# A change to a kernel

A Trainium2 kernel in Tile. Each change is traced through the code before it is run; then its result is given, and at the end why.

## The inputs

From the reference program:

~~~python
D_MODEL = 1024
BATCH = 1
SEQ = 512
DEPTH = 2
N_EVEN = (DEPTH + 1) // 2
N_ODD = DEPTH // 2
BLOCK = 128
D_FF = 2816
EPS = 1e-6
SB_HEADS = 8
SB_HEAD_DIM = 64
SB_WIDTH = SB_HEADS * SB_HEAD_DIM
SG_GROUPS = 8
SG_GROUP_DIM = 64
SG_WIDTH = SG_GROUPS * SG_GROUP_DIM
SG_CHUNK = 128
EVEN_IN = 3 * SB_WIDTH + 2 * SG_WIDTH
EVEN_MIX = SB_WIDTH + SG_WIDTH
MLA_HEADS = 16
MLA_NOPE = 64
MLA_ROPE = 32
MLA_QK = MLA_NOPE + MLA_ROPE
MLA_V = 64
MLA_Q_LORA = 512
MLA_KV_LORA = 256
MLA_IN = MLA_Q_LORA + MLA_KV_LORA + MLA_ROPE
MLA_MIX = MLA_HEADS * MLA_V
ROPE_THETA = 10000.0
MEM_TOKENS = 256
MEM_HEADS = 4
MEM_HEAD_DIM = D_MODEL // MEM_HEADS
kernel_name = 'hybrid_sb_gmlp_mla_macaron_trunk'
~~~

The reference program's inputs, by name, type and shape:

~~~text
x: float32 [1, 512, 1024]
mem: float32 [1, 256, 1024]
positions: int32 [1, 512]
ffn_pre_norm: float32 [2, 1024]
ffn_pre_w_gu: float32 [2, 1024, 5632]
ffn_pre_w_down: float32 [2, 2816, 1024]
mix_norm: float32 [2, 1024]
sbg_w_in: float32 [1, 1024, 2560]
sgu_ln_gain: float32 [1, 512]
sgu_ln_bias: float32 [1, 512]
sgu_w: float32 [1, 8, 128, 128]
sgu_b: float32 [1, 8, 128]
sbg_w_out: float32 [1, 1024, 1024]
mla_w_in: float32 [1, 1024, 800]
mla_q_lora_gain: float32 [1, 512]
mla_kv_lora_gain: float32 [1, 256]
mla_w_uq: float32 [1, 512, 1536]
mla_w_ukv: float32 [1, 256, 2048]
mla_q_gain: float32 [1, 96]
mla_k_gain: float32 [1, 96]
mla_w_out: float32 [1, 1024, 1024]
xmem_norm: float32 [2, 1024]
xmem_mem_norm: float32 [2, 1024]
xmem_wq: float32 [2, 1024, 1024]
xmem_wkv: float32 [2, 1024, 2048]
xmem_q_gain: float32 [2, 256]
xmem_k_gain: float32 [2, 256]
xmem_wo: float32 [2, 1024, 1024]
ffn_post_norm: float32 [2, 1024]
ffn_post_w_gu: float32 [2, 1024, 5632]
ffn_post_w_down: float32 [2, 2816, 1024]
~~~

## The kernel

This version passes the check below. Parts that the changes do not touch are left out, as marked.

~~~python
from contextlib import ExitStack
import concourse.bass as bass
import concourse.tile as tile
from concourse import mybir
from concourse.masks import make_identity
F32 = mybir.dt.float32
F32R = mybir.dt.float32r
I32 = mybir.dt.int32
AF = mybir.ActivationFunctionType
ALU = mybir.AluOpType
AX = mybir.AxisListType
P = 128
D = 1024
S = 512
KT = D // P
NT = S // P
FF = 2816
NFF = FF // P
EPS = 1e-6
M = 256
MT = M // P
class Trunk:
    def __init__(self, ctx, tc, a, stop=None):
# ... lines 24 to 27 left out
        self.cp = e(tc.tile_pool(name="const", bufs=1))
        self.xp = e(tc.tile_pool(name="xres", bufs=1))
        self.wr = e(tc.tile_pool(name="wraw", bufs=3))
        self.ws = e(tc.tile_pool(name="wsplit", bufs=4))
        self.hp = e(tc.tile_pool(name="hsplit", bufs=1))
        self.sp = e(tc.tile_pool(name="small", bufs=2))
        self.pA = e(tc.tile_pool(name="psA", bufs=2, space=bass.MemoryType.PSUM))
        self.constants()
    def queued(self):
        return self.tc.issue_after(self.pe.ins)
    def nm(self, s):
        self.uid += 1
        return f"{s}_{self.uid}"
    def t(self, pool, shape, tag, dt=F32, bufs=None):
        kw = {} if bufs is None else {"bufs": bufs}
        return pool.tile(shape, dt, tag=tag, name=self.nm(tag), **kw)
# ... lines 44 to 56 left out
    def split(self, hi, lo, src, eng_hi="act", eng_lo="dve"):
        nc = self.nc
        if eng_hi == "act":
            nc.scalar.copy(out=hi, in_=src)
        else:
            nc.vector.tensor_copy(out=hi, in_=src)
        e = nc.vector if eng_lo == "dve" else nc.gpsimd
        e.tensor_tensor(out=lo, in0=src, in1=hi.bitcast(F32), op=ALU.subtract)
    def gran(self, src, kt, cols, lo="pool"):
        nc = self.nc
        raw = self.t(self.wr, [P, kt * cols], "wr")
        nc.sync.dma_start(out=raw, in_=src)
        hi = self.t(self.ws, [P, kt * cols], "wh", F32R)
        lo_ = self.t(self.ws, [P, kt * cols], "wl", F32R)
        self.split(hi, lo_, raw, "act", lo)
        r = lambda z: z.rearrange("p (k c) -> p k c", k=kt)
        return r(hi), r(lo_)
    def mm3(self, out, A, B, start, stop):
        mm = self.nc.tensor.matmul
        mm(out, lhsT=A[0], rhs=B[0], start=start, stop=False, skip_group_check=True)
        mm(out, lhsT=A[0], rhs=B[1], start=False, stop=False, skip_group_check=True)
        self.pe = mm(out, lhsT=A[1], rhs=B[0], start=False, stop=stop, skip_group_check=True)
    def rsqrt(self, ssq, n, scale, eps, shape=None):
        nc, sp = self.nc, self.sp
        v = self.t(sp, [P, n], "rs_v", bufs=3)
        nc.vector.tensor_scalar(out=v, in0=ssq, scalar1=scale, scalar2=eps, op0=ALU.mult, op1=ALU.add)
        y = self.t(sp, [P, n], "rs_y", bufs=3)
        nc.vector.tensor_scalar(out=y.bitcast(I32), in0=v.bitcast(I32), scalar1=-0.5, scalar2=float(0x5F3759DF),
                                op0=ALU.mult, op1=ALU.add)
        u = self.t(sp, [P, n], "rs_u", bufs=2)
        for _ in range(3):
            nc.vector.tensor_tensor(out=u, in0=y, in1=y, op=ALU.mult)
            nc.vector.scalar_tensor_tensor(out=u, in0=u, scalar=-0.5, in1=v, op0=ALU.mult, op1=ALU.mult)
            nc.vector.scalar_tensor_tensor(out=y, in0=u, scalar=1.5, in1=y, op0=ALU.add, op1=ALU.mult)
        return y
    def prep(self, g, f):
        nc = self.nc
        if f == 0:
            self.hh, self.hl = [], []
        hh = self.t(self.hp, [P, S], f"hh{f}", F32R)
        hl = self.t(self.hp, [P, S], f"hl{f}", F32R)
        col = self.gc[:, g, f:f + 1]
        nc.scalar.activation(out=hh, in_=self.x[f], func=AF.Copy, scale=col)
        nc.vector.scalar_tensor_tensor(out=hl, in0=self.x[f], scalar=col, in1=hh.bitcast(F32),
                                       op0=ALU.mult, op1=ALU.subtract)
        self.hh.append(hh)
        self.hl.append(hl)
    def squares(self, f):
        nc = self.nc
        if f == 0:
            self.sqs = self.t(self.sp, [P, S], "sqs", bufs=1)
            nc.scalar.activation(out=self.sqs, in_=self.x[f], func=AF.Square)
        else:
            q = self.t(self.sp, [P, S], "sq", bufs=2)
            nc.scalar.activation(out=q, in_=self.x[f], func=AF.Square)
            nc.vector.tensor_tensor(out=self.sqs, in0=self.sqs, in1=q, op=ALU.add)
    def stats(self, pp, tag, bufs=None, bc=False):
        nc = self.nc
        ps = self.t(pp, [P, S], tag, bufs=bufs)
        for t in range(NT):
            nc.tensor.matmul(ps[:, t:t + 1], lhsT=self.sqs[:, t * P:(t + 1) * P], rhs=self.ones[:, 0:1],
                             start=(t == 0), stop=(t == NT - 1), skip_group_check=True)
        y = self.rsqrt(ps[:, 0:NT], NT, 1.0 / D, EPS)
        self.rc = self.t(self.sp, [P, NT], "rc", bufs=2)
        nc.vector.tensor_copy(out=self.rc, in_=y)
        if not bc:
            return
        dg = self.t(self.sp, [P, NT, P], "dg", bufs=1)
        for t in range(NT):
            nc.vector.tensor_scalar(out=dg[:, t, :], in0=self.ident, scalar1=self.rc[:, t:t + 1], scalar2=None,
                                    op0=ALU.mult)
        ps = self.t(pp, [P, S], tag, bufs=bufs)
        for t in range(NT):
            nc.tensor.matmul(ps[:, t * P:(t + 1) * P], lhsT=self.ones, rhs=dg[:, t, :],
                             start=(t == 0), stop=(t == NT - 1), skip_group_check=True)
        nc.scalar.copy(out=self.rbc, in_=ps)
    def psA(self, shape=None):
        return self.t(self.pA, shape or [P, S], "A")
    @staticmethod
    def run_all(steps):
        for _ in steps:
            pass
    def out_half(self, ps, w, src, kh, first):
        wh, wl = self.gran(w, 4, 256)
        for m in range(2):
            for k in range(4):
                c = slice(m * P, (m + 1) * P)
                self.mm3(ps[m], (wh[:, k, c], wl[:, k, c]), src[4 * kh + k], first and k == 0, not first and k == 3)
                yield
    def out_proj(self, pp, tag, w, src, order, g, begun=None):
# ... lines 147 to 160 left out
    def ffn(self, w_gu, w_dn, g_next, out=None):
        nc, tc = self.nc, self.tc
        with tc.tile_pool(name=self.nm("ffn"), bufs=1) as fp, \
                tc.tile_pool(name=self.nm("ffps"), bufs=5, space=bass.MemoryType.PSUM) as pp:
            H = NFF // 2
            for half in range(2):
# ... lines 167 to 188 left out
                for m in range(KT):
# ... lines 190 to 196 left out
                    if half == 1:
# ... lines 198 to 200 left out
                        if out is not None:
                            nc.sync.dma_start(out=out[m], in_=self.x[m])
    def tok_chunk(self, pp, tag, grans):
        ps = [self.t(pp, [P, 2, 256], tag, bufs=4) for _ in range(NT // 2)]
        for hf in range(2):
            wh, wl = self.gran(grans[hf], 4, 256)
            for k in range(4):
                kk = hf * 4 + k
                for t in range(NT):
                    c = slice(t * P, (t + 1) * P)
                    self.mm3(ps[t // 2][:, t % 2, :], (self.hh[kk][:, c], self.hl[kk][:, c]),
                             (wh[:, k, :], wl[:, k, :]), kk == 0 and t % 2 == 0, kk == KT - 1)
        return ps
    def even(self):
        nc, tc, a = self.nc, self.tc, self.a
        with ExitStack() as outer:
            op = outer.enter_context(tc.tile_pool(name="evo", bufs=1))
# ... lines 218 to 220 left out
            with tc.tile_pool(name="sgu", bufs=1) as p, \
                    tc.tile_pool(name="sgups", bufs=1, space=bass.MemoryType.PSUM) as pp:
                self.sgu(p, pp, v, og)
            with tc.tile_pool(name="sb", bufs=1) as p, \
                    tc.tile_pool(name="sbps", bufs=5, space=bass.MemoryType.PSUM) as pp:
# ... lines 226 to 230 left out
        lg = self.t(p, [P, 512], "lg")
# ... lines 232 to 243 left out
        st = self.t(p, [P, NT, 6], "bnst")
# ... lines 245 to 285 left out
    def stick(self, p, pp, v, ob, src):
        nc, a = self.nc, self.a
        AT = {1: (0, 0), 3: (0, 384), 2: (1, 0), 0: (2, 0)}
        BLK = ((1, 3), (2,), (0,))
        UW = (512, 256, 512)
        W = tuple(S - j * P for j in range(NT))
# ... lines 292 to 302 left out
        def strict(z, u):
            d = z.rearrange("p (b c) -> p b c", c=P)
            d = d[:, 0:4:3, :] if u == 0 else d[:, 0:1, :]
            nc.vector.tensor_tensor(out=d, in0=d, in1=neg[:, None, :].to_broadcast(list(d.shape)), op=ALU.add)
        def proj(qk, pr, s):
            ps = self.psA()
            wh, wl = self.gran(a["sbg_w_qk"][s * 4 + pr], KT, P, lo="dve")
# ... lines 310 to 321 left out
        qk = [[] for _ in range(4)]
        begun = {}
        def filler():
            for pr in range(1, 4):
                for s in range(2):
                    yield from proj(qk[pr], pr, s)
            for mp in range(2):
                begun[mp] = [self.psA() if mp == 0 else self.t(pp, [P, S], "z") for _ in range(2)]
                yield from self.out_half(begun[mp], a["sbg_w_out"][mp * 2 + 1], src, 1, True)
        fill = filler()
        def take(n):
            for _ in range(n):
                next(fill, None)
        def scores(h):
            q, k_ = qk[h // 2]
            r = slice(h % 2 * 64, h % 2 * 64 + 64)
            st = []
            for u in range(3):
                z = self.t(pp, [P, S], "z")
                n = UW[u]
                for i, j in enumerate(BLK[u]):
                    c = slice(j * P, (j + 1) * P)
                    o = AT[j][1]
                    self.mm3(z[:, o:o + W[j]], (k_[0][r, c], k_[1][r, c]), (q[0][r, j * P:], q[1][r, j * P:]),
                             i == 0, False)
                x1 = self.t(p, [P, n], f"t1{u}", bufs=2)
                x2 = self.t(p, [P, n], f"t2{u}", bufs=2)
                xh = self.t(p, [P, n], f"th{u}", F32R, bufs=2)
                xl = self.t(p, [P, n], f"tl{u}", F32R, bufs=2)
                z = z[:, 0:n]
                strict(z, u)
                nc.scalar.activation(out=x1, in_=z, func=AF.Abs)
                nc.scalar.activation(out=x1, in_=x1, func=AF.Exp, scale=-1.0)
                nc.scalar.activation(out=x1, in_=x1, func=AF.Ln, bias=1.0)
                nc.vector.scalar_tensor_tensor(out=x2, in0=z, scalar=0.0, in1=x1, op0=ALU.max, op1=ALU.add)
                self.split(xh, xl, x2, "dve", "dve")
                st.append((z, x2, (xh, xl)))
            return st
        def weights(st):
            for u in range(3):
                z, x2, _ = st[u]
                todo = [(j, jj) for j in BLK[u] for jj in range(j, NT)]
                for i, (j, jj) in enumerate(todo):
                    src, so = AT[jj]
                    o = AT[j][1] + (jj - j) * P
                    for e in range(2):
                        nc.tensor.matmul(z[:, o:o + W[jj]], lhsT=negU if jj == j else negO,
                                         rhs=st[src][2][e][:, so:so + W[jj]], start=False,
                                         stop=(i == len(todo) - 1 and e == 1), skip_group_check=True)
                nc.scalar.activation(out=x2, in_=z, func=AF.Exp)
        def values(h, st):
            if h % 2 == 0:
                self.av = self.t(pp, [P, S], "av", bufs=1)
            r = slice(h % 2 * 64, h % 2 * 64 + 64)
            for j in range(NT):
                u, o = AT[j]
                nc.tensor.matmul(self.av[r, j * P:], lhsT=v[:, j, h * 64:(h + 1) * 64], rhs=st[u][1][:, o:o + W[j]],
                                 start=(j == 0), stop=(j == NT - 1), skip_group_check=True)
            if h % 2 == 1:
                self.split(*ob[h // 2], self.av, "act", "dve")
        with self.tc.issue_after(self.last_act.ins):
            nc.scalar.preload_act_table_set("natural_log_exp_and_others")
        for s in range(2):
            self.run_all(proj(qk[0], 0, s))
        take(2)
        old = None
        for h in range(8):
            st = scores(h)
            take(4)
            if old is not None:
                values(h - 1, old)
            take(4)
            weights(st)
            old = st
        values(7, old)
        self.run_all(fill)
        return begun
    def rope_tables(self, p, op):
        nc, a = self.nc, self.a
        n = NT * 16
        T = lambda tag: self.t(p, [P, n], tag)
# ... lines 403 to 410 left out
        for t in range(NT):
            nc.vector.tensor_scalar(out=r[:, t * 16:(t + 1) * 16], in0=inv, scalar1=pf[:, t:t + 1], scalar2=None,
                                    op0=ALU.mult)
        ts, stt = nc.vector.tensor_scalar, nc.vector.scalar_tensor_tensor
        tmp = T("rtmp")
        def digit(out, src, unit):
            m = 1.5 * 2.0 ** 23 * unit
            ts(out=out, in0=src, scalar1=m, scalar2=None, op0=ALU.add)
            ts(out=out, in0=out, scalar1=-m, scalar2=None, op0=ALU.add)
        C = (6.283203125, -1.7814338207244873e-05, -3.4824552130885422e-09)
        k, kh, km, kl = T("rk0"), T("rkh"), T("rkm"), T("rkl")
        def sub(c, d):
            stt(out=r, in0=d, scalar=-C[c], in1=r, op0=ALU.mult, op1=ALU.add)
        ts(out=k, in0=r, scalar1=0.15915494309189535, scalar2=None, op0=ALU.mult)
        digit(kh, k, 2.0 ** 24)
        stt(out=tmp, in0=kh, scalar=-1.0, in1=k, op0=ALU.mult, op1=ALU.add)
        digit(km, tmp, 2.0 ** 12)
        stt(out=tmp, in0=km, scalar=-1.0, in1=tmp, op0=ALU.mult, op1=ALU.add)
        digit(kl, tmp, 1.0)
        for c, d in ((0, kh), (0, km), (1, kh), (0, kl), (1, km), (1, kl), (2, kh), (2, km), (2, kl)):
            sub(c, d)
        ts(out=k, in0=r, scalar1=0.15915494309189535, scalar2=None, op0=ALU.mult)
        digit(kl, k, 1.0)
        for c in range(3):
            sub(c, kl)
        ts(out=r, in0=r, scalar1=3.1415925, scalar2=-3.1415925, op0=ALU.min, op1=ALU.max)
        ab = T("rab")
        stt(out=ab, in0=r, scalar=-1.0, in1=r, op0=ALU.mult, op1=ALU.max)
        ts(out=ab, in0=ab, scalar1=-1.0, scalar2=1.5707963267948966, op0=ALU.mult, op1=ALU.add)
        sin, cos = T("rsin"), T("rcos")
        nc.scalar.activation(out=sin, in_=r, func=AF.Sin)
        nc.scalar.activation(out=cos, in_=ab, func=AF.Sin)
        out = []
        for w in range(2):
            tb = {}
            for nm, half, tri in (("c1", 0, cos), ("s2", 1, sin), ("s1", 0, sin), ("c2", 1, cos)):
                z = self.t(op, [P, NT, 16], f"rt{w}{nm}")
                for t in range(NT):
                    nc.vector.tensor_tensor(out=z[:, t, :], in0=tri[:, t * 16:(t + 1) * 16], in1=rg[:, 2 * w + half, :],
                                            op=ALU.mult)
                tb[nm] = z
            out.append(tb)
        return out
    def mla(self):
        nc, tc, a = self.nc, self.tc, self.a
        H = 16
        with ExitStack() as outer:
            op = outer.enter_context(tc.tile_pool(name="mlo", bufs=1))
            with tc.tile_pool(name="rope", bufs=1) as p:
                tq, tk = self.rope_tables(p, op)
            lg = self.t(op, [P, 6], "lorag")
            gk2 = self.t(op, [96, 2], "gqk2")
            for dst, src in ((lg, "lora_gain"), (gk2, "qk_gain")):
                nc.sync.dma_start(out=dst, in_=a[src])
            gqk = self.t(op, [96, 1], "gqk1")
            nc.vector.tensor_tensor(out=gqk, in0=gk2[:, 0:1], in1=gk2[:, 1:2], op=ALU.mult)
            neg = self.t(op, [P, P], "cneg")
            nc.gpsimd.memset(neg, 0.0)
            nc.gpsimd.affine_select(out=neg, in_=neg, pattern=[[-1, P]], compare_op=ALU.is_ge, fill=-1e30, base=0,
                                    channel_multiplier=1)
            cT = [(self.t(op, [P, S], f"ch{f}", F32R), self.t(op, [P, S], f"cl{f}", F32R)) for f in range(6)]
            krr = self.t(op, [P, NT, 32], "krr")
            skr = self.t(op, [P, NT], "skr")
            with tc.tile_pool(name="mli", bufs=1) as p, \
                    tc.tile_pool(name="mlips", bufs=4, space=bass.MemoryType.PSUM) as pp:
                self.mla_in(p, pp, cT, krr, skr, lg, tk)
            o = []
            with tc.tile_pool(name="mlal", bufs=1) as pl, tc.tile_pool(name="mla", bufs=1) as p, \
                    tc.tile_pool(name="mlaps", bufs=1, space=bass.MemoryType.PSUM) as pp:
                self.mla_attn(p, pl, pp, cT, krr, skr, gqk, neg, tq, o)
            with tc.tile_pool(name="mlops", bufs=4, space=bass.MemoryType.PSUM) as pp:
                self.out_proj(pp, "mm", a["mla_w_out"], o, (0, 1), 5)
    def lora(self, p, pp, c, n, ss, cT, lg, j0):
        nc = self.nc
        rs = self.rsqrt(ss, NT, 1.0 / n, EPS)
        for t in range(NT):
            nc.vector.tensor_scalar(out=c[:, t, :], in0=c[:, t, :], scalar1=rs[:, t:t + 1], scalar2=None, op0=ALU.mult)
        for f in range(n // P):
            ps = self.t(pp, [P, S], "tp", bufs=2)
            for t in range(NT):
                nc.tensor.transpose(out=ps[:, t * P:(t + 1) * P], in_=c[:, t, f * P:(f + 1) * P], identity=self.ident)
            hi, lo = cT[j0 + f]
            col = lg[:, j0 + f:j0 + f + 1]
            nc.scalar.activation(out=hi, in_=ps, func=AF.Copy, scale=col)
            nc.vector.scalar_tensor_tensor(out=lo, in0=ps, scalar=col, in1=hi.bitcast(F32), op0=ALU.mult,
                                           op1=ALU.subtract)
    def mla_in(self, p, pp, cT, krr, skr, lg, tk):
        nc, a = self.nc, self.a
        w = a["mla_w_inq"]
        cq = self.t(p, [P, NT, 512], "cq")
        ckv = self.t(p, [P, NT, 256], "ckv")
        kr = self.t(p, [P, NT, 32], "kr")
        scr = self.t(p, [P, 512], "lscr")
        s1 = self.t(p, [P, NT], "ls1")
        s2 = self.t(p, [P, NT], "ls2")
        ps = [self.t(pp, [P, S], "mm") for _ in range(NT)]
        for g, (k0, nk) in enumerate(((0, 3), (3, 3), (6, 2))):
            wh, wl = self.gran(a["mla_w_inkv"][:, k0 * 288:(k0 + nk) * 288], nk, 288)
            for k in range(nk):
                kk = k0 + k
                for t in range(NT):
                    cs = slice(t * P, (t + 1) * P)
                    self.mm3(ps[t][:, 0:288], (self.hh[kk][:, cs], self.hl[kk][:, cs]), (wh[:, k, :], wl[:, k, :]),
                             kk == 0, kk == KT - 1)
        self.stats(pp, "tp", 2)
        for t in range(NT):
            r = self.rc[:, t:t + 1]
            nc.scalar.activation(out=ckv[:, t, :], in_=ps[t][:, 0:256], func=AF.Copy, scale=r)
            nc.scalar.activation(out=kr[:, t, :], in_=ps[t][:, 256:288], func=AF.Copy, scale=r)
            nc.scalar.activation(out=scr[:, 0:256], in_=ckv[:, t, :], func=AF.Square, accum_out=s2[:, t:t + 1])
            nc.scalar.activation(out=scr[:, 0:32], in_=kr[:, t, :], func=AF.Square, accum_out=skr[:, t:t + 1])
        self.lora(p, pp, ckv, 256, s2, cT, lg, 4)
        tm = self.t(p, [P, NT, 16], "krt")
        for o, (x, y, op) in enumerate((("c1", "s2", ALU.subtract), ("s1", "c2", ALU.add))):
            oo = krr[:, :, o * 16:(o + 1) * 16]
            nc.vector.tensor_tensor(out=oo, in0=kr[:, :, 0:16], in1=tk[x], op=ALU.mult)
            nc.vector.tensor_tensor(out=tm, in0=kr[:, :, 16:32], in1=tk[y], op=ALU.mult)
            nc.vector.tensor_tensor(out=oo, in0=oo, in1=tm, op=op)
        for c in range(2):
            ps = self.tok_chunk(pp, "mm", [w[c * 2], w[c * 2 + 1]])
            for t in range(NT):
                nc.scalar.activation(out=cq[:, t, c * 256:(c + 1) * 256], in_=ps[t // 2][:, t % 2, :], func=AF.Copy,
                                     scale=self.rc[:, t:t + 1])
        for t in range(NT):
            nc.scalar.activation(out=scr, in_=cq[:, t, :], func=AF.Square, accum_out=s1[:, t:t + 1])
        self.lora(p, pp, cq, 512, s1, cT, lg, 0)
    def mla_attn(self, p, pl, pp, cT, krr, skr, gqk, neg, tq, o):
        nc, a = self.nc, self.a
        G = 4
        LEAD1, LEAD2, STEP = 5.2, 6, 3.2
        KENG = nc.vector
        tt, ts = nc.vector.tensor_tensor, nc.vector.tensor_scalar
        def norms(st, w0, w1):
            ss = st["ss"]
            if w0 == 0:
                tt(out=ss[:, 0], in0=ss[:, 0], in1=skr[:, :, None].to_broadcast([P, NT, G]), op=ALU.add)
            y = self.rsqrt(ss[:, w0:w1].rearrange("p w t g -> p (w t g)"), (w1 - w0) * NT * G, 1.0 / 96, EPS)
            return y.rearrange("p (w t g) -> p w t g", t=NT, g=G)
        def qscale(st, y):
            st["s"] = self.t(p, [P, NT, G], "sqr", bufs=2)
            ts(out=st["s"], in0=y, scalar1=96 ** -0.5, scalar2=None, op0=ALU.mult)
        def knorm(st, y, eng):
            st["ks"] = ks = self.t(p, [P, NT, G, 96], "ks", bufs=2)
            by = lambda d: y[:, :, :, None].to_broadcast([P, NT, G, d])
            eng.tensor_tensor(out=ks[:, :, :, 0:64], in0=st["kn"], in1=by(64), op=ALU.mult)
            eng.tensor_tensor(out=ks[:, :, :, 64:96], in0=krr[:, :, None, :].to_broadcast([P, NT, G, 32]), in1=by(32),
                              op=ALU.mult)
        def proj_kv(st, g, t):
            if t == 0:
                st["wkv"] = self.gran(a["mla_w_ukv"][g], 2, 512)
                st["v"] = self.t(p, [P, NT, G, 64], "vs", bufs=3)
                st["kn"] = self.t(p, [P, NT, G, 64], "kn", bufs=1)
                if g == 0:
                    st["ss"] = self.t(p, [P, 2, NT, G], "ssqk", bufs=2)
            cs = slice(t * P, (t + 1) * P)
            ps = self.psA()
            wh, wl = st["wkv"]
            for k in range(2):
                self.mm3(ps, (cT[4 + k][0][:, cs], cT[4 + k][1][:, cs]), (wh[:, k, :], wl[:, k, :]), k == 0, k == 1)
            z = ps.rearrange("p (g d) -> p g d", g=G)
            nc.scalar.copy(out=st["kn"][:, t], in_=z[:, :, 0:64])
            nc.scalar.copy(out=st["v"][:, t], in_=z[:, :, 64:128])
            s2 = self.t(p, [P, G, 64], "prk", bufs=1)
            nc.scalar.activation(out=s2, in_=z[:, :, 0:64], func=AF.Square)
            nc.vector.tensor_reduce(out=st["ss"][:, 0, t, :], in_=s2, axis=AX.X, op=ALU.add)
            if t < NT - 1:
                return
            if g == 0:
                knorm(st, norms(st, 0, 1)[:, 0], nc.vector)
            else:
                y = norms(st, 0, 2)
                qscale(st, y[:, 1])
                knorm(st, y[:, 0], KENG)
        def proj_q(st, g, t):
            if t == 0:
                st["wq"] = [self.gran(a["mla_w_uq"][2 * g + i], 2, 384) for i in range(2)]
                st["qs"] = self.t(p, [P, NT, G, 96], "qs", bufs=2)
                if g > 0:
                    st["ss"] = self.t(p, [P, 2, NT, G], "ssqk", bufs=2)
            cs = slice(t * P, (t + 1) * P)
            qs = st["qs"]
            ps = self.t(pp, [P, S], "lg", bufs=3) if g == 0 else self.psA()
            for k in range(4):
                wh, wl = st["wq"][k // 2]
                self.mm3(ps[:, 0:384], (cT[k][0][:, cs], cT[k][1][:, cs]), (wh[:, k % 2, :], wl[:, k % 2, :]),
                         k == 0, k == 3)
            nc.scalar.copy(out=qs[:, t].rearrange("p g d -> p (g d)"), in_=ps[:, 0:384])
            s1 = self.t(p, [P, G, 96], "prs", bufs=1)
            nc.scalar.activation(out=s1.rearrange("p g d -> p (g d)"), in_=ps[:, 0:384], func=AF.Square)
            nc.vector.tensor_reduce(out=st["ss"][:, 1, t, :], in_=s1, axis=AX.X, op=ALU.add)
            if t < NT - 1:
                return
            if g == 0:
                qscale(st, norms(st, 1, 2)[:, 0])
            bc = lambda z: z[:, :, None, :].to_broadcast([P, NT, G, 16])
            q1, q2 = qs[:, :, :, 64:80], qs[:, :, :, 80:96]
            w = [self.t(p, [P, NT, G, 16], f"qr{i}", bufs=1) for i in range(3)]
            tt(out=w[0], in0=q1, in1=bc(tq["c1"]), op=ALU.mult)
            tt(out=w[1], in0=q1, in1=bc(tq["s1"]), op=ALU.mult)
            tt(out=w[2], in0=q2, in1=bc(tq["s2"]), op=ALU.mult)
            tt(out=q1, in0=w[0], in1=w[2], op=ALU.subtract)
            tt(out=w[2], in0=q2, in1=bc(tq["c2"]), op=ALU.mult)
            tt(out=q2, in0=w[1], in1=w[2], op=ALU.add)
        def turn(st, h):
            r = []
            for src, nm in ((st["qs"], "q"), (st["ks"], "k")):
                ps = self.t(pp, [P, S], "pt", bufs=2)
                for t in range(NT):
                    self.pe = nc.tensor.transpose(out=ps[0:96, t * P:(t + 1) * P], in_=src[:, t, h, :], identity=self.ident)
                hi = self.t(p, [96, S], f"{nm}Th", F32R, bufs=3)
                lo = self.t(p, [96, S], f"{nm}Tl", F32R, bufs=3)
                z = ps[0:96, :]
                if nm == "q":
                    self.split(hi, lo, z, "act", "dve")
                else:
                    nc.scalar.activation(out=hi, in_=z, func=AF.Copy, scale=gqk)
                    nc.vector.scalar_tensor_tensor(out=lo, in0=z, scalar=gqk, in1=hi.bitcast(F32), op0=ALU.mult,
                                                   op1=ALU.subtract)
                r.append((hi, lo))
            return r
        QA = {3: (0, 0), 2: (1, 0), 0: (1, 384), 1: (2, 0)}
        KA = {0: (0, 0), 1: (1, 0), 3: (1, 384), 2: (2, 0)}
        gs = [{} for _ in range(4)]
        def filler():
            for g in range(1, 4):
                for t in range(NT):
                    proj_q(gs[g], g, t)
                    yield 1.9
                for t in range(NT):
                    proj_kv(gs[g], g, t)
                    yield 1.3
        fill = filler()
        debt = [0.0]
        def take(us, queue=True):
            debt[0] += us
            while debt[0] > 0.0:
                if queue:
                    with self.queued():
                        c = next(fill, None)
                else:
                    c = next(fill, None)
                if c is None:
                    return
                debt[0] -= c
        def scores(n, qk):
            g, h = divmod(n, G)
            (qh, ql), (kh, kl) = qk
            pb = []
            nm = self.t(p, [P, NT], "anm", bufs=2)
            sm = self.t(p, [P, NT], "asm", bufs=2)
            s_ = gs[g]["s"]
            for u, blks in enumerate(((3,), (2, 0), (1,))):
                z = self.t(pp, [P, S], "lg", bufs=3)
                for x, i in enumerate(blks):
                    c0 = QA[i][1]
                    wd = (i + 1) * P
                    c = slice(i * P, wd)
                    self.mm3(z[:, c0:c0 + wd], (qh[:, c], ql[:, c]), (kh[:, 0:wd], kl[:, 0:wd]), x == 0, True)
                n_ = len(blks)
                d0 = QA[blks[0]][1] + blks[0] * P
                d = z[:, d0:d0 + n_ * P].rearrange("p (b c) -> p b c", c=P)
                tt(out=d, in0=d, in1=neg[:, None, :].to_broadcast([P, n_, P]), op=ALU.add)
                pt = self.t(pl, [P, 512 if u < 2 else 256], f"pb{u}", bufs=2)
                for i in blks:
                    c0 = QA[i][1]
                    wd = (i + 1) * P
                    nc.vector.tensor_reduce(out=nm[:, i:i + 1], in_=z[:, c0:c0 + wd], axis=AX.X, op=ALU.max, negate=True)
                ii = slice(blks[-1], blks[0] + 1, 2)
                tt(out=nm[:, ii], in0=nm[:, ii], in1=s_[:, ii, h], op=ALU.mult)
                for i in blks:
                    c0 = QA[i][1]
                    wd = (i + 1) * P
                    nc.scalar.activation(out=pt[:, c0:c0 + wd], in_=z[:, c0:c0 + wd], func=AF.Exp, scale=s_[:, i, h:h + 1],
                                         bias=nm[:, i:i + 1], accum_out=sm[:, i:i + 1])
                nc.vector.reciprocal(out=sm[:, ii], in_=sm[:, ii])
                for i in blks:
                    c0 = QA[i][1]
                    wd = (i + 1) * P
                    ts(out=pt[:, c0:c0 + wd], in0=pt[:, c0:c0 + wd], scalar1=sm[:, i:i + 1], scalar2=None, op0=ALU.mult)
                pb.append(pt)
            return pb, z[:, 256:512]
        def weights(pb, half):
            wT = []
            for u, blks in enumerate(((0,), (1, 3), (2,))):
                ps = self.t(pp, [P, S], "pt", bufs=2) if u < 2 else half
                for j in blks:
                    c0 = KA[j][1]
                    for i in range(j, NT):
                        uu, q0 = QA[i]
                        self.pe = nc.tensor.transpose(out=ps[:, c0 + (i - j) * P:c0 + (i - j + 1) * P],
                                                      in_=pb[uu][:, q0 + j * P:q0 + (j + 1) * P], identity=self.ident)
                wd = 512 if u < 2 else 256
                w = self.t(pl, [P, wd], f"wT{u}", bufs=2)
                if u < 2:
                    nc.scalar.copy(out=w, in_=ps[:, 0:wd])
                else:
                    nc.vector.tensor_copy(out=w, in_=ps[:, 0:wd])
                wT.append(w)
            return wT
        def values(n, wT):
            g, h = divmod(n, G)
            if n % 2 == 0:
                self.av = self.t(pp, [P, S], "av", bufs=1)
            r = slice((n % 2) * 64, (n % 2) * 64 + 64)
            for j in range(NT):
                u, c0 = KA[j]
                wd = S - j * P
                self.pe = nc.tensor.matmul(self.av[r, j * P:], lhsT=gs[g]["v"][:, j, h, :],
                                           rhs=wT[u][:, c0:c0 + wd], start=(j == 0), stop=(j == NT - 1), skip_group_check=True)
            if n % 2 == 1:
                f = n // 2
                hi = self.t(self.hp, [P, S], f"hh{f}", F32R)
                lo = self.t(self.hp, [P, S], f"hl{f}", F32R)
                self.split(hi, lo, self.av, "act", "dve")
                o.append((hi, lo))
        for t in range(NT):
            proj_kv(gs[0], 0, t)
        for t in range(NT):
            proj_q(gs[0], 0, t)
        take(LEAD2, False)
        def ahead(n):
            st = gs[n // G]
            while "s" not in st:
                with self.queued():
                    next(fill)
            with self.queued():
                return turn(st, n % G)
        qk = [turn(gs[0], 0), turn(gs[0], 1)]
        old = None
        for n in range(16):
            with self.queued():
                pb = scores(n, qk.pop(0))
            if old is not None:
                with self.queued():
                    values(n - 1, old)
            if n < 14:
                qk.append(ahead(n + 2))
            take(STEP)
            with self.queued():
                old = weights(*pb)
        values(15, old)
    def xmem(self, l):
        nc, tc, a = self.nc, self.tc, self.a
        with ExitStack() as outer:
            e = outer.enter_context
            op = e(tc.tile_pool(name=self.nm("xo"), bufs=1))
            o = [(self.t(op, [P, S], f"oh{f}", F32R), self.t(op, [P, S], f"ol{f}", F32R)) for f in range(KT)]
            kT = [[(self.t(op, [P, M], f"kh{h}{d}", F32R), self.t(op, [P, M], f"kl{h}{d}", F32R)) for d in range(2)]
                  for h in range(4)]
            V = [(self.t(op, [P, MT, 256], f"vh{h}", F32R), self.t(op, [P, MT, 256], f"vl{h}", F32R)) for h in range(4)]
            gg = self.t(op, [P, 4], "gg")
            nc.sync.dma_start(out=gg, in_=a["xg"][l])
            gqk = self.t(op, [P, 2], "gqk")
            nc.vector.tensor_tensor(out=gqk, in0=gg[:, 0:2], in1=gg[:, 2:4], op=ALU.mult)
            with tc.tile_pool(name=self.nm("xkv"), bufs=1) as p, \
                    tc.tile_pool(name=self.nm("xkvps"), bufs=3, space=bass.MemoryType.PSUM) as pp:
                self.memkv(p, pp, l, kT, V, gqk)
            with tc.tile_pool(name=self.nm("xat"), bufs=1) as p, \
                    tc.tile_pool(name=self.nm("xatps"), bufs=6, space=bass.MemoryType.PSUM) as pp:
                self.memattn(p, pp, l, o, kT, V)
                self.out_proj(pp, "at", a["xmem_wo"][l], o, (0, 1), 8 + l)
    def memkv(self, p, pp, l, kT, V, gqk):
# ... lines 773 to 775 left out
        for f in range(KT):
# ... lines 777 to 780 left out
            lo = self.t(p, [P, M], f"ml{f}", F32R)
            nc.scalar.activation(out=hi, in_=raw, func=AF.Copy, scale=col)
            nc.vector.scalar_tensor_tensor(out=lo, in0=raw, scalar=col, in1=hi.bitcast(F32), op0=ALU.mult,
                                           op1=ALU.subtract)
            if f == 0:
                nc.scalar.activation(out=sq, in_=raw, func=AF.Square)
            else:
                nc.scalar.activation(out=raw, in_=raw, func=AF.Square)
                nc.gpsimd.tensor_tensor(out=sq, in0=sq, in1=raw, op=ALU.add)
            mh.append(hi)
            ml.append(lo)
        rm = None
        fin = None
        for c in range(8):
            h = c // 2
            ps = self.t(pp, [P, MT, 256], "mm")
            for hf in range(2):
                wh, wl = self.gran(a["xmem_wkv"][l, c * 2 + hf], 4, 256, lo="dve")
                for k in range(4):
                    kk = hf * 4 + k
                    for m in range(MT):
                        cs = slice(m * P, (m + 1) * P)
                        self.mm3(ps[:, m, :], (mh[kk][:, cs], ml[kk][:, cs]), (wh[:, k, :], wl[:, k, :]),
                                 kk == 0 and m == 0, kk == KT - 1)
            if rm is None:
                st = self.t(pp, [P, S], "at")
                for m in range(MT):
                    nc.tensor.matmul(st[:, m:m + 1], lhsT=sq[:, m * P:(m + 1) * P], rhs=self.ones[:, 0:1],
                                     start=(m == 0), stop=(m == MT - 1), skip_group_check=True)
                y = self.rsqrt(st[:, 0:MT], MT, 1.0 / D, EPS)
                rm = self.t(p, [P, MT], "rm")
                nc.vector.tensor_copy(out=rm, in_=y)
                self.stats(pp, "at")
            if c % 2 == 1:
                tv = self.t(p, [P, MT, 256], "tv", bufs=2)
                for m in range(MT):
                    nc.scalar.activation(out=tv[:, m, :], in_=ps[:, m, :], func=AF.Copy, scale=rm[:, m:m + 1])
                self.split(*V[h], tv, "dve", "pool")
                if c == 7:
                    fin()
                continue
            if fin is not None:
                fin()
            tk = self.t(p, [P, MT, 256], "tk", bufs=2)
            ss = self.t(p, [P, MT], "kss", bufs=2)
            scr = self.t(p, [P, 256], "kscr", bufs=2)
            for m in range(MT):
                nc.scalar.activation(out=tk[:, m, :], in_=ps[:, m, :], func=AF.Copy, scale=rm[:, m:m + 1])
                nc.scalar.activation(out=scr, in_=tk[:, m, :], func=AF.Square, accum_out=ss[:, m:m + 1])
            rk = self.rsqrt(ss, MT, 1.0 / 256, EPS)
            for m in range(MT):
                nc.vector.tensor_scalar(out=tk[:, m, :], in0=tk[:, m, :], scalar1=rk[:, m:m + 1], scalar2=None,
                                        op0=ALU.mult)
            def fin(tk=tk, h=h):
                for d in range(2):
                    pt = self.t(pp, [P, S], "at")
                    for m in range(MT):
                        nc.tensor.transpose(out=pt[:, m * P:(m + 1) * P], in_=tk[:, m, d * P:(d + 1) * P],
                                            identity=self.ident)
                    hi, lo = kT[h][d]
                    col = gqk[:, d:d + 1]
                    nc.scalar.activation(out=hi, in_=pt[:, 0:M], func=AF.Copy, scale=col)
                    nc.vector.scalar_tensor_tensor(out=lo, in0=pt[:, 0:M], scalar=col, in1=hi.bitcast(F32),
                                                   op0=ALU.mult, op1=ALU.subtract)
    def memattn(self, p, pp, l, o, kT, V):
        nc, a = self.nc, self.a
        def proj(h, d):
            ps = self.psA()
            wh, wl = self.gran(a["xmem_wq"][l, 2 * h + d], KT, P)
            for k in range(KT):
                self.mm3(ps, (wh[:, k, :], wl[:, k, :]), (self.hh[k], self.hl[k]), k == 0, k == KT - 1)
            hi = self.t(p, [P, S], f"qh{d}", F32R, bufs=2)
            lo = self.t(p, [P, S], f"ql{d}", F32R, bufs=2)
            self.split(hi, lo, ps, "act", "dve")
            sq = self.t(p, [P, S], f"qs{d}")
            nc.scalar.activation(out=sq, in_=ps, func=AF.Square)
            return (hi, lo), sq
        rc2 = self.t(p, [P, NT], "rc2")
        nc.vector.tensor_tensor(out=rc2, in0=self.rc, in1=self.rc, op=ALU.mult)
        nxt = [proj(0, 0), proj(0, 1)]
        for h in range(4):
            q, qs = zip(*nxt)
            nxt = []
            st = self.t(pp, [P, S], "at")
            nc.vector.tensor_tensor(out=qs[0], in0=qs[0], in1=qs[1], op=ALU.add)
            for t in range(NT):
                nc.tensor.matmul(st[:, t:t + 1], lhsT=qs[0][:, t * P:(t + 1) * P], rhs=self.ones[:, 0:1],
                                 start=(t == 0), stop=(t == NT - 1), skip_group_check=True)
            w = self.t(p, [P, NT], "qw", bufs=2)
            nc.vector.tensor_tensor(out=w, in0=st[:, 0:NT], in1=rc2, op=ALU.mult)
            y = self.rsqrt(w, NT, 1.0 / 256, EPS)
            sc = self.t(p, [P, NT], "qsc", bufs=2)
            nc.vector.scalar_tensor_tensor(out=sc, in0=y, scalar=1.0 / 16, in1=self.rc, op0=ALU.mult, op1=ALU.mult)
            nb = self.t(p, [P, NT], "qnb", bufs=2)
            sm = self.t(p, [P, NT], "qsm", bufs=2)
            pb = self.t(p, [P, NT, M], "pb", bufs=2)
            for tt in range(2):
                lg = self.t(pp, [P, 2, M], "at")
                for t2 in range(2):
                    c = slice((2 * tt + t2) * P, (2 * tt + t2 + 1) * P)
# ... lines 881 to 912 left out
    def dump(self):
        for f in range(KT):
            self.nc.sync.dma_start(out=self.a["out"][f], in_=self.x[f])
# ... lines 916 to 932 left out
def build(tc, a, stop=None):
    with ExitStack() as ctx:
        Trunk(ctx, tc, a, stop).run()
def _layouts(i):
    import numpy as np
    A = lambda z: np.ascontiguousarray(z)
    def grans(w, nk, nc):
        K, N = w.shape
        r = w.reshape(K // (P * nk), nk, P, N // nc, nc)
        return A(r.transpose(3, 0, 2, 1, 4).reshape(-1, P, nk * nc))
    def cols(v):
        return v.reshape(-1, P).T
# ... lines 945 to 947 left out
    norms = [i["ffn_pre_norm"], i["mix_norm"], i["xmem_norm"], i["xmem_mem_norm"], i["ffn_post_norm"]]
# ... lines 949 to 982 left out
def kernel(**inputs):
# ... lines 984 to 988 left out
    a = {k: nc.dram_tensor(f"in_{k}", v.shape, mybir.dt.from_np(v.dtype), kind="ExternalInput").ap()
         for k, v in arrays.items()}
    a["out"] = nc.dram_tensor("out", (KT, P, S), F32, kind="ExternalOutput").ap()
# ... lines 992 to 996 left out
~~~

## The check

Each version is built for the chip and then run in the instruction-level simulator with its race detector on. The run must end, and the outputs must be finite and agree with the reference within bounds. A version can fail by a data race, a semaphore race, a deadlock, NaN or inf, wrong values, a read of memory that it has not written, or a refusal by the build. The simulator fills memory that was never written with NaN and refuses most reads of bytes that still belong to an earlier tile. Tile gives a tile its slot at its first write; tiles of one tag take their slots in the order in which the code first writes them, while other ready work may be reordered; a deadlock over slots is found when the kernel is built.

## Change 1, to the kernel above

~~~diff
--- before.py
+++ after.py
@@ -503,7 +503,16 @@
         scr = self.t(p, [P, 512], "lscr")
         s1 = self.t(p, [P, NT], "ls1")
         s2 = self.t(p, [P, NT], "ls2")
-        ps = [self.t(pp, [P, S], "mm") for _ in range(NT)]
+        for c in range(2):
+            ps = self.tok_chunk(pp, "mm", [w[c * 2], w[c * 2 + 1]])
+            if c == 0:
+                self.stats(pp, "tp", 2)
+            for t in range(NT):
+                nc.scalar.activation(out=cq[:, t, c * 256:(c + 1) * 256], in_=ps[t // 2][:, t % 2, :], func=AF.Copy,
+                                     scale=self.rc[:, t:t + 1])
+        for t in range(NT):
+            nc.scalar.activation(out=scr, in_=cq[:, t, :], func=AF.Square, accum_out=s1[:, t:t + 1])
+        ps = [self.t(pp, [P, S], "mm", bufs=4) for _ in range(NT)]
         for g, (k0, nk) in enumerate(((0, 3), (3, 3), (6, 2))):
             wh, wl = self.gran(a["mla_w_inkv"][:, k0 * 288:(k0 + nk) * 288], nk, 288)
             for k in range(nk):
@@ -512,12 +521,12 @@
                     cs = slice(t * P, (t + 1) * P)
                     self.mm3(ps[t][:, 0:288], (self.hh[kk][:, cs], self.hl[kk][:, cs]), (wh[:, k, :], wl[:, k, :]),
                              kk == 0, kk == KT - 1)
-        self.stats(pp, "tp", 2)
+        self.lora(p, pp, cq, 512, s1, cT, lg, 0)
         for t in range(NT):
             r = self.rc[:, t:t + 1]
             nc.scalar.activation(out=ckv[:, t, :], in_=ps[t][:, 0:256], func=AF.Copy, scale=r)
+            nc.scalar.activation(out=scr[:, 0:256], in_=ckv[:, t, :], func=AF.Square, accum_out=s2[:, t:t + 1])
             nc.scalar.activation(out=kr[:, t, :], in_=ps[t][:, 256:288], func=AF.Copy, scale=r)
-            nc.scalar.activation(out=scr[:, 0:256], in_=ckv[:, t, :], func=AF.Square, accum_out=s2[:, t:t + 1])
             nc.scalar.activation(out=scr[:, 0:32], in_=kr[:, t, :], func=AF.Square, accum_out=skr[:, t:t + 1])
         self.lora(p, pp, ckv, 256, s2, cT, lg, 4)
         tm = self.t(p, [P, NT, 16], "krt")
@@ -526,29 +535,17 @@
             nc.vector.tensor_tensor(out=oo, in0=kr[:, :, 0:16], in1=tk[x], op=ALU.mult)
             nc.vector.tensor_tensor(out=tm, in0=kr[:, :, 16:32], in1=tk[y], op=ALU.mult)
             nc.vector.tensor_tensor(out=oo, in0=oo, in1=tm, op=op)
-        for c in range(2):
-            ps = self.tok_chunk(pp, "mm", [w[c * 2], w[c * 2 + 1]])
-            for t in range(NT):
-                nc.scalar.activation(out=cq[:, t, c * 256:(c + 1) * 256], in_=ps[t // 2][:, t % 2, :], func=AF.Copy,
-                                     scale=self.rc[:, t:t + 1])
-        for t in range(NT):
-            nc.scalar.activation(out=scr, in_=cq[:, t, :], func=AF.Square, accum_out=s1[:, t:t + 1])
-        self.lora(p, pp, cq, 512, s1, cT, lg, 0)
     def mla_attn(self, p, pl, pp, cT, krr, skr, gqk, neg, tq, o):
         nc, a = self.nc, self.a
         G = 4
-        LEAD1, LEAD2, STEP = 5.2, 6, 3.2
-        KENG = nc.vector
+        LEAD2 = 14
+        FILL = [(0, 1, 1)] + [(1, 0, 1)] * 8 + [(0, 0, 0)] * 8
         tt, ts = nc.vector.tensor_tensor, nc.vector.tensor_scalar
-        def norms(st, w0, w1):
+        def norms(st):
             ss = st["ss"]
-            if w0 == 0:
-                tt(out=ss[:, 0], in0=ss[:, 0], in1=skr[:, :, None].to_broadcast([P, NT, G]), op=ALU.add)
-            y = self.rsqrt(ss[:, w0:w1].rearrange("p w t g -> p (w t g)"), (w1 - w0) * NT * G, 1.0 / 96, EPS)
+            tt(out=ss[:, 0], in0=ss[:, 0], in1=skr[:, :, None].to_broadcast([P, NT, G]), op=ALU.add)
+            y = self.rsqrt(ss.rearrange("p w t g -> p (w t g)"), 2 * NT * G, 1.0 / 96, EPS)
             return y.rearrange("p (w t g) -> p w t g", t=NT, g=G)
-        def qscale(st, y):
-            st["s"] = self.t(p, [P, NT, G], "sqr", bufs=2)
-            ts(out=st["s"], in0=y, scalar1=96 ** -0.5, scalar2=None, op0=ALU.mult)
         def knorm(st, y, eng):
             st["ks"] = ks = self.t(p, [P, NT, G, 96], "ks", bufs=2)
             by = lambda d: y[:, :, :, None].to_broadcast([P, NT, G, d])
@@ -560,8 +557,6 @@
                 st["wkv"] = self.gran(a["mla_w_ukv"][g], 2, 512)
                 st["v"] = self.t(p, [P, NT, G, 64], "vs", bufs=3)
                 st["kn"] = self.t(p, [P, NT, G, 64], "kn", bufs=1)
-                if g == 0:
-                    st["ss"] = self.t(p, [P, 2, NT, G], "ssqk", bufs=2)
             cs = slice(t * P, (t + 1) * P)
             ps = self.psA()
             wh, wl = st["wkv"]
@@ -575,21 +570,18 @@
             nc.vector.tensor_reduce(out=st["ss"][:, 0, t, :], in_=s2, axis=AX.X, op=ALU.add)
             if t < NT - 1:
                 return
-            if g == 0:
-                knorm(st, norms(st, 0, 1)[:, 0], nc.vector)
-            else:
-                y = norms(st, 0, 2)
-                qscale(st, y[:, 1])
-                knorm(st, y[:, 0], KENG)
+            y = norms(st)
+            st["s"] = self.t(p, [P, NT, G], "sqr", bufs=3)
+            ts(out=st["s"], in0=y[:, 1], scalar1=96 ** -0.5, scalar2=None, op0=ALU.mult)
+            knorm(st, y[:, 0], nc.vector if g == 0 else nc.gpsimd)
         def proj_q(st, g, t):
             if t == 0:
                 st["wq"] = [self.gran(a["mla_w_uq"][2 * g + i], 2, 384) for i in range(2)]
                 st["qs"] = self.t(p, [P, NT, G, 96], "qs", bufs=2)
-                if g > 0:
-                    st["ss"] = self.t(p, [P, 2, NT, G], "ssqk", bufs=2)
+                st["ss"] = self.t(p, [P, 2, NT, G], "ssqk", bufs=2)
             cs = slice(t * P, (t + 1) * P)
             qs = st["qs"]
-            ps = self.t(pp, [P, S], "lg", bufs=3) if g == 0 else self.psA()
+            ps = self.psA()
             for k in range(4):
                 wh, wl = st["wq"][k // 2]
                 self.mm3(ps[:, 0:384], (cT[k][0][:, cs], cT[k][1][:, cs]), (wh[:, k % 2, :], wl[:, k % 2, :]),
@@ -600,17 +592,16 @@
             nc.vector.tensor_reduce(out=st["ss"][:, 1, t, :], in_=s1, axis=AX.X, op=ALU.add)
             if t < NT - 1:
                 return
-            if g == 0:
-                qscale(st, norms(st, 1, 2)[:, 0])
             bc = lambda z: z[:, :, None, :].to_broadcast([P, NT, G, 16])
             q1, q2 = qs[:, :, :, 64:80], qs[:, :, :, 80:96]
             w = [self.t(p, [P, NT, G, 16], f"qr{i}", bufs=1) for i in range(3)]
-            tt(out=w[0], in0=q1, in1=bc(tq["c1"]), op=ALU.mult)
-            tt(out=w[1], in0=q1, in1=bc(tq["s1"]), op=ALU.mult)
-            tt(out=w[2], in0=q2, in1=bc(tq["s2"]), op=ALU.mult)
-            tt(out=q1, in0=w[0], in1=w[2], op=ALU.subtract)
-            tt(out=w[2], in0=q2, in1=bc(tq["c2"]), op=ALU.mult)
-            tt(out=q2, in0=w[1], in1=w[2], op=ALU.add)
+            rt = (nc.vector if g == 0 else nc.gpsimd).tensor_tensor
+            rt(out=w[0], in0=q1, in1=bc(tq["c1"]), op=ALU.mult)
+            rt(out=w[1], in0=q1, in1=bc(tq["s1"]), op=ALU.mult)
+            rt(out=w[2], in0=q2, in1=bc(tq["s2"]), op=ALU.mult)
+            rt(out=q1, in0=w[0], in1=w[2], op=ALU.subtract)
+            rt(out=w[2], in0=q2, in1=bc(tq["c2"]), op=ALU.mult)
+            rt(out=q2, in0=w[1], in1=w[2], op=ALU.add)
         def turn(st, h):
             r = []
             for src, nm in ((st["qs"], "q"), (st["ks"], "k")):
@@ -632,26 +623,21 @@
         KA = {0: (0, 0), 1: (1, 0), 3: (1, 384), 2: (2, 0)}
         gs = [{} for _ in range(4)]
         def filler():
-            for g in range(1, 4):
+            for g in range(G):
                 for t in range(NT):
                     proj_q(gs[g], g, t)
-                    yield 1.9
+                    yield
                 for t in range(NT):
                     proj_kv(gs[g], g, t)
-                    yield 1.3
+                    yield
         fill = filler()
-        debt = [0.0]
-        def take(us, queue=True):
-            debt[0] += us
-            while debt[0] > 0.0:
+        def take(n, queue=True):
+            for _ in range(n):
                 if queue:
                     with self.queued():
-                        c = next(fill, None)
+                        next(fill)
                 else:
-                    c = next(fill, None)
-                if c is None:
-                    return
-                debt[0] -= c
+                    next(fill)
         def scores(n, qk):
             g, h = divmod(n, G)
             (qh, ql), (kh, kl) = qk
@@ -688,11 +674,11 @@
                     wd = (i + 1) * P
                     ts(out=pt[:, c0:c0 + wd], in0=pt[:, c0:c0 + wd], scalar1=sm[:, i:i + 1], scalar2=None, op0=ALU.mult)
                 pb.append(pt)
-            return pb, z[:, 256:512]
-        def weights(pb, half):
-            wT = []
-            for u, blks in enumerate(((0,), (1, 3), (2,))):
-                ps = self.t(pp, [P, S], "pt", bufs=2) if u < 2 else half
+            return pb
+        def weights(pb, wT, units):
+            for u in units:
+                blks = ((0,), (1, 3), (2,))[u]
+                ps = self.t(pp, [P, S], "pt", bufs=2)
                 for j in blks:
                     c0 = KA[j][1]
                     for i in range(j, NT):
@@ -706,7 +692,6 @@
                 else:
                     nc.vector.tensor_copy(out=w, in_=ps[:, 0:wd])
                 wT.append(w)
-            return wT
         def values(n, wT):
             g, h = divmod(n, G)
             if n % 2 == 0:
@@ -723,32 +708,32 @@
                 lo = self.t(self.hp, [P, S], f"hl{f}", F32R)
                 self.split(hi, lo, self.av, "act", "dve")
                 o.append((hi, lo))
-        for t in range(NT):
-            proj_kv(gs[0], 0, t)
-        for t in range(NT):
-            proj_q(gs[0], 0, t)
         take(LEAD2, False)
         def ahead(n):
-            st = gs[n // G]
-            while "s" not in st:
+            assert "s" in gs[n // G]
+            with self.queued():
+                return turn(gs[n // G], n % G)
+        qk = [turn(gs[0], 0), turn(gs[0], 1)]
+        pb = None
+        for n in range(17):
+            old = pb
+            if n < 16:
                 with self.queued():
-                    next(fill)
-            with self.queued():
-                return turn(st, n % G)
-        qk = [turn(gs[0], 0), turn(gs[0], 1)]
-        old = None
-        for n in range(16):
-            with self.queued():
-                pb = scores(n, qk.pop(0))
+                    pb = scores(n, qk.pop(0))
+            if old is not None:
+                wT = []
+                with self.queued():
+                    weights(old, wT, (0, 1))
+                take(FILL[n][0])
+                with self.queued():
+                    weights(old, wT, (2,))
+            if n < 14:
+                qk.append(ahead(n + 2))
+            take(FILL[n][1])
             if old is not None:
                 with self.queued():
-                    values(n - 1, old)
-            if n < 14:
-                qk.append(ahead(n + 2))
-            take(STEP)
-            with self.queued():
-                old = weights(*pb)
-        values(15, old)
+                    values(n - 1, wT)
+            take(FILL[n][2])
     def xmem(self, l):
         nc, tc, a = self.nc, self.tc, self.a
         with ExitStack() as outer:
~~~

### Trace

1. The hunks in order.
 - `mla_in`: the cq loop over `tok_chunk(pp, "mm", ...)` moves first, with `stats` after its first chunk. The inkv tiles get explicit `bufs=4`, and `lora(cq)` now precedes the ckv copies. The ckv Square moves before the kr copy.
 - `mla_attn` constants: `LEAD2 = 14`, and a 17-entry `FILL` replaces `STEP`.
 - `norms` takes both halves of `ss` at once; `qscale` is gone and "sqr" has `bufs=3`.
 - `knorm` and the rotary products run on gpsimd for g > 0.
 - `proj_q` always uses `psA` and always creates `ss`.
 - `filler` covers g = 0..3; `take` counts steps.
 - `scores` returns `pb`; `weights` appends chosen units into `wT`, and unit 2 uses tag "pt".
 - The main loop has 17 trips, with weights and values one head late.

2. `mla_in`, PSUM. "mm" has 4 slots and "tp" has 2; with the two psA banks that makes 8. Chunk c=0 takes two "mm" tiles and c=1 two more. The four inkv tiles then reuse those slots, in order, after the `cq` activations that read them. Those activations need `self.rc`, and `stats` is called at c=0 before them, so it is written first. Nothing on that path needs an inkv tile, so no cycle forms.

3. `mla_in`, accumulation. In `tok_chunk` a tile holds two 256-column groups in one 2 KiB bank. Start is set only for `kk == 0 and t % 2 == 0`. The Trainium skill's PSUM page says that this first matmul clears the written-bits over the whole bank on its quadrants, and that a later matmul without the flag overwrites where the bit is clear. So t=1 at kk=0 overwrites and then accumulates. Each inkv tile has its own bank and starts at kk=0. Reuse of a bank after `cq` is therefore clean.

4. `mla_in`, names. Inside the c loop `ps` is the chunk list; afterwards it is rebound to four inkv tiles, and `lora` has a local `ps`. The ckv copies then read `ps[t]` of inkv, as they should. `lora(cq)` reads `s1`, written by four `accum_out` Squares earlier. The moved ckv Square reads `ckv[:, t, :]`, written on the preceding line. `scr` is rewritten each time, and Tile orders those writes. `cT[0..3]` and `cT[4..5]` are still all filled before `mla_attn`.

5. Does the generator run out? `take` calls `next(fill)` with no default. The filler yields 4 × 8 = 32 times. Calls: 14 from LEAD2; trip 0 has old None, so only FILL[0][1] and FILL[0][2] run, giving 2; trips 1 to 8 give 2 each, 16. Total 32, and the 32nd call stops at the last yield with all work traced. Trips 9 to 16 take 0.

6. Are the asserts in `ahead` met? `st["s"]` is set at step 8 of a group.
 - Group 1 finishes at step 16, the end of trip 0; `ahead(4)` comes at trip 2.
 - Group 2 finishes at step 24, the end of trip 4; `ahead(8)` comes at trip 6.
 - Group 3 finishes at step 32, the end of trip 8; `ahead(12)` comes at trip 10.
 The two `turn(gs[0], ...)` calls follow 14 steps, so `qs` and `ks` of group 0 exist.

7. `ss` and `norms`. `proj_q` runs before `proj_kv` in each group and creates `ss`. Four reduces fill row 1 and four fill row 0 before `norms` at kv t=3. The flattened width is 2*4*4 = 32, and `y[:, 1]`, `y[:, 0]` are [P, 4, 4]. All 32 columns are written before the read.

8. "qs" with `bufs=2`. Step 17, `proj_q(gs[2], 2, 0)`, falls in trip 1 at `take(FILL[n][0])`. Its `nc.scalar.copy(out=qs[:, t]...` needs group 0's slot. Group 0's last reader is `turn(gs[0], 3)`, traced later in trip 1 by `ahead(3)`. Can the two wait on each other?
 - The queued edges bind only PE instructions. The unit 2 transposes of `weights` queue behind the matmuls of step 17, and the turn's transposes behind those.
 - Step 17's matmuls write a psA tile and read `cT` and `wq`; they do not need `qs`. psA's earlier tiles (steps 15, 16) are freed by copies into `kn`, `v` and `prk`.
 - `wq` is granules 6 and 7 counted from 0, on four slots; they need granules 2 and 3 (kv of group 0, first q of group 1), both finished with.
 - "pt" slots are drained by copies that do not need `qs`.
 The blocked scalar copy waits; other ready ScalarE work may be placed ahead of it, and `turn` does not need that copy. It holds one psA bank, and no other psA tile is needed before the turn. The loop opens.

9. The same shape recurs at step 25 in trip 5: group 3's `qs` needs group 1's slot, whose last reader is `ahead(7)` in trip 5 after that take. The same chain opens it; one psA bank is held.

10. The other ring tags.
 - "ks": group 2 at step 24 (trip 4), group 0 last read in trip 1; group 3 at step 32 (trip 8), group 1 last read in trip 5.
 - "vs", three slots: group 3 at step 29 (trip 7), group 0 last read by `values(3)` in trip 4.
 - "kn", one slot: group 2 writes it at step 21, and group 1's `knorm` was traced at step 16.
 - "sqr", three slots: group 3 at step 32, group 0 last read by `scores(3)`.
 - "qTh" and its mates, three slots: head n+2 is made after `scores(n)`, displacing head n-1.
 - "pb", two slots: `scores(n)` displaces head n-2, whose `weights` ran in trip n-1.
 - "wT": two slots, used within one trip.

11. `weights` unit 2. blks (2,), KA[2] = (2, 0): i=2 and i=3 fill columns 0 to 255 of a fresh "pt" tile, and `ps[:, 0:256]` is exactly what is copied. Sources: i=2 is QA (1,0), columns 256 to 383 of pb1; i=3 is QA (0,0), columns 256 to 383 of pb0. Both written by the Exp. PSUM: lg 3, pt 2, av 1, psA 2, total 8.

12. Engines. The gpsimd operands are `qs`, `qr`, the rope tables, `kn`, `krr`, `ks` and the rs_y tile, all SBUF; the rule that GpSimd cannot touch PSUM is kept. Lanes stay on their own partitions, and Tile issues the waits. In trip 16, `pb` keeps head 15, `old` takes it, `values(15, wT)` follows, and `o` receives eight pairs.

13. Weighing. Left-out lines of `__init__`, `run` and `out_proj` are not judged; the changed code calls them no differently. The riskiest new access is group 2's write into "qs" ahead of group 0's last read in code order. It is closed because `turn` needs only PE work that never waits on that write. SBUF growth is one 64-byte slot. The forecast is a pass, with slot deadlock as the residual risk.

Verdict before the run: it passes the check (chance of passing: 82 in 100).

### Result

The version passed the check.

## Why change 1 passed

A near version deadlocked:

~~~text
DeadlockException: Deadlock detected!
Tile wh_2559_14083 (needed by I-14085, InstTensorCopy from kernel.py::60) is waiting for a slot of tag 'wh' of pool 'wsplit' (bufs=4); all of that tag's slots are held by wh_2263_12873, wh_2266_12879, wh_2325_13133, wh_2556_14053.
Tile qs_2268_12883 (needed by I-12898, InstTensorCopy from kernel.py::598) is waiting for a slot of tag 'qs' of pool 'mla' (bufs=2); all of that tag's slots are held by qs_2104_12202, qs_2167_12464.
Tile wr_2583_14206 (needed by I-14207, InstDMACopy from kernel.py::68) is waiting for a slot of tag 'wr' of pool 'wraw' (bufs=3); all of that tag's slots are held by wr_2558_14081, wr_2569_14128, wr_2572_14158.
[cut]
~~~

From that version to this one (the hunks that bear on the fault; 6 others are left out):

~~~diff
--- before.py
+++ after.py
@@ -527,28 +536,15 @@
             nc.vector.tensor_tensor(out=tm, in0=kr[:, :, 16:32], in1=tk[y], op=ALU.mult)
             nc.vector.tensor_tensor(out=oo, in0=oo, in1=tm, op=op)
-        for c in range(2):
-            ps = self.tok_chunk(pp, "mm", [w[c * 2], w[c * 2 + 1]])
-            for t in range(NT):
-                nc.scalar.activation(out=cq[:, t, c * 256:(c + 1) * 256], in_=ps[t // 2][:, t % 2, :], func=AF.Copy,
-                                     scale=self.rc[:, t:t + 1])
-        for t in range(NT):
-            nc.scalar.activation(out=scr, in_=cq[:, t, :], func=AF.Square, accum_out=s1[:, t:t + 1])
-        self.lora(p, pp, cq, 512, s1, cT, lg, 0)
     def mla_attn(self, p, pl, pp, cT, krr, skr, gqk, neg, tq, o):
         nc, a = self.nc, self.a
         G = 4
-        LEAD2 = 10
-        FILL = [(1.3, 0, 3.0)] * 17
-        KENG = nc.vector
+        LEAD2 = 14
+        FILL = [(0, 1, 1)] + [(1, 0, 1)] * 8 + [(0, 0, 0)] * 8
         tt, ts = nc.vector.tensor_tensor, nc.vector.tensor_scalar
-        def norms(st, w0, w1):
+        def norms(st):
             ss = st["ss"]
-            if w0 == 0:
-                tt(out=ss[:, 0], in0=ss[:, 0], in1=skr[:, :, None].to_broadcast([P, NT, G]), op=ALU.add)
-            y = self.rsqrt(ss[:, w0:w1].rearrange("p w t g -> p (w t g)"), (w1 - w0) * NT * G, 1.0 / 96, EPS)
+            tt(out=ss[:, 0], in0=ss[:, 0], in1=skr[:, :, None].to_broadcast([P, NT, G]), op=ALU.add)
+            y = self.rsqrt(ss.rearrange("p w t g -> p (w t g)"), 2 * NT * G, 1.0 / 96, EPS)
             return y.rearrange("p (w t g) -> p w t g", t=NT, g=G)
-        def qscale(st, y):
-            st["s"] = self.t(p, [P, NT, G], "sqr", bufs=2)
-            ts(out=st["s"], in0=y, scalar1=96 ** -0.5, scalar2=None, op0=ALU.mult)
         def knorm(st, y, eng):
             st["ks"] = ks = self.t(p, [P, NT, G, 96], "ks", bufs=2)
@@ -634,24 +624,19 @@
         gs = [{} for _ in range(4)]
         def filler():
-            for g in range(1, 4):
+            for g in range(G):
                 for t in range(NT):
                     proj_q(gs[g], g, t)
-                    yield 1.9
+                    yield
                 for t in range(NT):
                     proj_kv(gs[g], g, t)
-                    yield 1.3
+                    yield
         fill = filler()
-        debt = [0.0]
-        def take(us, queue=True):
-            debt[0] += us
-            while debt[0] > 0.0:
+        def take(n, queue=True):
+            for _ in range(n):
                 if queue:
                     with self.queued():
-                        c = next(fill, None)
+                        next(fill)
                 else:
-                    c = next(fill, None)
-                if c is None:
-                    return
-                debt[0] -= c
+                    next(fill)
         def scores(n, qk):
             g, h = divmod(n, G)
~~~

The place closest to breaking is "qs" with `bufs=2`. A group's first `proj_q` copy into `qs` must wait until `turn` has read the last head of the group two before. While it waits, its psA bank stays taken, and psA has two.

`FILL = [(0, 1, 1)] + [(1, 0, 1)] * 8 + [(0, 0, 0)] * 8` lets just one such step come before that turn. Step 17 precedes `ahead(3)` in trip 1, and step 25 precedes `ahead(7)` in trip 5. One bank stays free, so the queued PE work reaches the transposes.

The near version paced by time: `LEAD2 = 10`, `(1.3, 0, 3.0)`, `yield 1.9`, `yield 1.3`. Its debt puts group 3's q step t=0 at the end of trip 3, t=1 and t=2 in trip 4, and t=3 in trip 5, all before `ahead(7)`. Steps t=0 and t=1 hold both psA banks; t=2 cannot start, and the turn is queued behind it.

The message fits. Counting tile names, qs_2104, qs_2167 and qs_2268 are groups 1, 2 and 3 (gaps 63 and 101), and wh_2263 and wh_2266 are group 3's `wq`. The psA entry is likely in the part cut off; wh_2559 and wr_2583 are later waiters.

The rule on slots is the one stated under "The check"; the queue edge comes from `queued`.

The trace in hindsight. The forecast was right. Step 8 decided it, with step 9: it found the write into "qs" ahead of the last read, and closed it because the blocked copy "holds one psA bank, and no other psA tile is needed before the turn". That count is what the near version breaks.

Recounted: 14 + 2 + 16 = 32 steps against 32 yields; group ends at steps 16, 24 and 32 fall in trips 0, 4 and 8; granules 6 and 7 take the slots of 2 and 3; PSUM is 3 + 2 + 1 + 2 = 8. 

The pass settles the slot doubt of step 13 for this build, and the asserts in `ahead`. No verdict rested on left-out lines. Chip behaviour: not run.

To carry over. When filler steps are re-paced in a queued PE stream, count how many steps that write a still-held ring slot come before that slot's last reader, and compare the count with the PSUM banks those steps hold.
